# A change to a kernel

A Trainium2 kernel in raw Bass. Each change is traced through the code before it is run; then its result is given, and at the end why.

## The inputs

From the reference program:

~~~python
D_MODEL = 1024
BATCH = 1
SEQ = 512
DEPTH = 2
HEAD_DIM = 64
GROUP_HEADS = 4
GROUP_WIDTH = GROUP_HEADS * HEAD_DIM
N_GROUPS = 4
D_MIX = N_GROUPS * GROUP_WIDTH
NSA_HEADS = GROUP_HEADS
GDN_HEADS = GROUP_HEADS
MLSTM_HEADS = GROUP_HEADS
CMP_STRIDE = 16
CMP_BLOCK = 2 * CMP_STRIDE
CMP_HIDDEN = 256
SLC_BLOCK = 64
N_SLC = 16
N_LOCAL_SLC = 2
WINDOW = 512
Q_BLOCK = 128
FORCE = 1e6
N_BUCKETS = 32
MAX_DISTANCE = 128
SC_WIDTH = 3
GDN_CONV = 4
GDN_CHUNK = 64
MLSTM_CHUNK = 64
D_FF = 2816
N_SUBLAYERS = 3
EPS = 1e-6
D_IN = sum(s for _, s in IN_LAYOUT)
D_MIX_2 = D_MODEL
D_SGU = D_MIX_2 // 2
SGU_GROUPS = 4
SGU_GROUP_DIM = D_SGU // SGU_GROUPS
CHUNK = 128
D_ATTN = D_MIX_2 - D_SGU
N_HEADS = 4
HEAD_DIM_2 = D_ATTN // N_HEADS // 2
V_HEAD_DIM = 2 * HEAD_DIM_2
ROT_DIM = HEAD_DIM_2 // 4
ROPE_THETA = 500000.0
CONV_WIDTH = 3
D_IN_2 = 2 * D_SGU + 3 * D_ATTN
_first_inputs = second_inputs
_narrow_inputs = second_inputs
_drawn_inputs = setup_inputs
def setup_inputs(seed=0):
    out = dict(first_inputs(seed))
    for name, value in second_inputs(seed + 1).items():
        if name != "x":
            out[name + "_2"] = value
    return out
def setup_inputs(seed=0):
    import zlib
    import numpy as np
    out = dict(_drawn_inputs(seed))
    spreads = {}
    factors = {'q_norm_g': 8.0,
     'k_norm_g': 8.0,
     'gdn_norm_g': 8.0,
     'mlstm_norm_g': 8.0,
     'mix_norm_g': 2.828,
     'lambda_q1_2': 4.917,
     'lambda_k1_2': 3.483}
    for name, (base, spread) in spreads.items():
        noise = np.random.default_rng([zlib.crc32(name.encode()), seed]).standard_normal(out[name].shape)
        drawn = base * np.exp(spread * noise) if base else spread * noise
        out[name] = jnp.asarray(drawn.astype(out[name].dtype))
    for name, factor in factors.items():
        out[name] = (out[name] * factor).astype(out[name].dtype)
    return out
~~~

## The kernel

This version passes the check below. Parts that the changes do not touch are left out, as marked.

~~~python
from contextlib import ExitStack
import numpy as np
import concourse.bass as bass
from concourse import mybir
F32 = mybir.dt.float32
F32R = mybir.dt.float32r
I32 = mybir.dt.int32
ALU = mybir.AluOpType
ACT = mybir.ActivationFunctionType
AX = mybir.AxisListType
P = 128
T = 512
TT = T // P
D = 1024
KT = D // P
L = 2
FF = 2816
FT = FF // P
KH = FT // 2
EPS = 1e-6
NMOD = 9 * KT
N_NEXT = 3 * KT
# ... lines 23 to 25 left out
U_DN1 = U_UP1 + 2 * FT
U_IN = U_DN1 + 2 * KT
N_IN = 30
C_UNITS = 8
N_MIX = N_IN + C_UNITS
U_OUT = U_IN + N_MIX
U_UP2 = U_OUT + KT
# ... lines 33 to 48 left out
V_IN = 0
N_IN2 = 20
V_OUT = V_IN + N_IN2
V_UP = V_OUT + KT
# ... lines 53 to 70 left out
K_BE, K_GC, K_A, K_M, NCOL = 12, 16, 20, 24, 28
# ... lines 72 to 91 left out
    at = {}
# ... lines 93 to 161 left out
    at = {}
# ... lines 163 to 187 left out
X_ID, X_ONE, X_BO, X_CM, X_CMT, X_SA, X_CS, X_SG, X_EPS = 0, P, 2 * P, 3 * P, 4 * P, 5 * P, 5 * P + 4, 5 * P + 32, 5 * P + 33
# ... lines 189 to 191 left out
X_ROT = X_TRI + P
# ... lines 193 to 201 stand in the diff
# ... lines 202 to 204 left out
    "c_xu": 20, "c_zp": 24, "c_pu": 24, "c_u": 2, "c_uc": 2, "c_w": 2, "c_wc": 2, "c_wp": 3, "c_vn": 8,
# ... lines 206 to 219 stand in the diff
    return 2 * (u + 1) - (u + 1) // TT
# ... lines 221 to 310 left out
def build(nc, a, out):
    ctx = ExitStack()
    with ctx:
# ... lines 314 to 325 left out
        xT = place("xT", [P, KT, T])
        hH = place("hH", [P, KT, T], F32R)
        hL = place("hL", [P, KT, T], F32R)
        gH = place("gH", [P, FT, T], F32R)
        gL = place("gL", [P, FT, T], F32R)
        wR = [place(f"wR{i}", [P, KH, P]) for i in range(2)]
        wH = [place(f"wH{i}", [P, KH, P], F32R) for i in range(2)]
        wL = [place(f"wL{i}", [P, KH, P], F32R) for i in range(2)]
# ... lines 334 to 337 left out
        third = [place(f"third{i}", [P, KT, P], F32R) for i in range(2)]
        sumsq = place("sumsq", [P, T])
        sqt = place("sqt", [P, T])
        rstd = place("rstd", [P, T])
        xn = place("xn", [P, 2, T])
        hf = place("hf", [P, 2, T])
# ... lines 344 to 346 left out
        cst = place("cst", [P, X_END])
        pars = [place(f"par{i}", [P, max(C_END1, E_END)]) for i in range(2)]
        par = pars[0]
        mod = place("mod", [P, NMOD + N_NEXT])
        modA = place("modA", [P, 3 * KT])
        gate = place("gate", [P, 3 * KT])
# ... lines 353 to 360 left out
        pm = place("pm", [P, 2 * FT, T], at=o_g)
# ... lines 362 to 380 left out
        COL = pmv("COL", 33.5, [P, TT, NCOL])
        EM = pmv("EM", 33.75, [P, TT, H])
        EGC = pmv("EGC", 33.78125, [P, TT, H])
        NGC = pmv("NGC", 33.8125, [P, TT, H])
# ... lines 385 to 433 left out
        MX = place("MX", [P, 12], at=o_s + 1088 + 256)
# ... lines 435 to 474 left out
        ident = cst[:, X_ID:X_ID + P]
        ones = cst[:, X_ONE:X_ONE + P]
# ... lines 477 to 481 left out
        eps = cst[:, X_EPS:X_EPS + 1]
        eps64 = cst[:, X_E64:X_E64 + 1]
        bank = [ctx.enter_context(nc.psum_tensor(f"bank{i}", [P, 512], F32)) for i in range(8)]
# ... lines 485 to 488 left out
        S = Names()
        layer_sems = []
        names = {}
        def sem(name, layered=True):
            s = ctx.enter_context(nc.semaphore(name))
            if layered:
                layer_sems.append(s)
                names[s.num] = name
            return s
        S.const_in = sem("const_in", False)
        S.x_in = sem("x_in", False)
        S.x_turned = sem("x_turned", False)
        S.x_copied = sem("x_copied", False)
        S.tab_in = sem("tab_in", False)
        S.tab_set = sem("tab_set", False)
        S.bias_ps = sem("bias_ps", False)
        S.bias_sb = sem("bias_sb", False)
        S.bias_out = sem("bias_out", False)
        S.skew_in = sem("skew_in", False)
        S.bm_ps = sem("bm_ps", False)
        S.bm_set = sem("bm_set", False)
        S.cb_set = sem("cb_set", False)
        S.fin = sem("fin", False)
        S.stored0 = sem("stored0", False)
        S.stored1 = sem("stored1", False)
        S.pos_in = sem("pos_in", False)
# ... lines 515 to 520 stand in the diff
        S.ada0_in2 = sem("ada0_in2", False)
        S.ada0_done = sem("ada0_done", False)
        S.w_in0 = sem("w_in0")
        S.w_in1 = sem("w_in1")
        S.w_hi = sem("w_hi")
        S.w_lo = sem("w_lo")
        S.w_used = sem("w_used")
        S.sil = sem("sil")
        S.g_mul = sem("g_mul")
# ... lines 530 to 535 stand in the diff
        S.ada_in2 = sem("ada_in2")
        S.ada_in3 = sem("ada_in3")
        S.ada_sum = sem("ada_sum")
        S.ada_done = sem("ada_done")
        S.mod_set = sem("mod_set")
        S.pool = sem("pool")
        S.sumsq = sem("sumsq")
        S.ms = sem("ms")
# ... lines 544 to 550 stand in the diff
        S.mixc_in1 = sem("mixc_in1")
        S.mixc_in2 = sem("mixc_in2")
        S.mixc_in3 = sem("mixc_in3")
        S.pm = sem("pm")
        S.cv = sem("cv")
        S.conv_silu = sem("conv_silu")
        S.g_sig = sem("g_sig")
        S.sm_v = sem("sm_v")
        S.sm_a = sem("sm_a")
        S.ar_ps = sem("ar_ps")
        S.colp = sem("colp")
        S.b_pool = sem("b_pool")
        S.b_cv = sem("b_cv")
        S.b_ss = sem("b_ss")
        S.b_rs = sem("b_rs")
        S.n_sq = sem("n_sq")
        S.n_ss = sem("n_ss")
        S.n_rs = sem("n_rs")
        S.n_out = sem("n_out")
        S.d_nmp = sem("d_nmp")
        S.d_nm = sem("d_nm")
        S.d_vt = sem("d_vt")
        S.d_vd = sem("d_vd")
        S.d_one = sem("d_one")
        S.d_s = sem("d_s")
        S.d_wd = sem("d_wd")
        S.d_wt = sem("d_wt")
        S.d_nd = sem("d_nd")
        S.d_post = sem("d_post")
        S.d_sv = sem("d_sv")
        S.o_sq = sem("o_sq")
        S.o_v = sem("o_v")
        S.o_rs = sem("o_rs")
        S.o_t = sem("o_t")
        S.c_kt = sem("c_kt")
        S.c_v1 = sem("c_v1")
        S.c_vt = sem("c_vt")
        S.c_a = sem("c_a")
        S.c_bp = sem("c_bp")
        S.c_gp = sem("c_gp")
        S.c_grp = sem("c_grp")
        S.c_v2 = sem("c_v2")
        S.c_kk = sem("c_kk")
        S.c_kq = sem("c_kq")
        S.c_qd = sem("c_qd")
        S.c_xt = sem("c_xt")
        S.c_nk = sem("c_nk")
        S.c_z = sem("c_z")
        S.c_zc = sem("c_zc")
        S.c_xz = sem("c_xz")
        S.c_xu = sem("c_xu")
        S.c_zp = sem("c_zp")
        S.c_pu = sem("c_pu")
        S.c_u = sem("c_u")
        S.c_uc = sem("c_uc")
        S.c_w = sem("c_w")
        S.c_wc = sem("c_wc")
        S.c_wp = sem("c_wp")
        S.c_vn = sem("c_vn")
        S.c_o = sem("c_o")
        S.c_od = sem("c_od")
        S.c_sp = sem("c_sp")
        S.c_st = sem("c_st")
        S.a_x2 = sem("a_x2")
        S.a_x2h = sem("a_x2h")
        S.a_x2l = sem("a_x2l")
        S.a_v = sem("a_v")
        S.a_hid = sem("a_hid")
        S.a_v6 = sem("a_v6")
        S.a_yc = sem("a_yc")
        S.a_he = sem("a_he")
        S.a_kc = sem("a_kc")
        S.a_kcs = sem("a_kcs")
        S.a_kcr = sem("a_kcr")
        S.a_vt = sem("a_vt")
        S.a_cl = sem("a_cl")
        S.a_cv = sem("a_cv")
        S.a_ce = sem("a_ce")
        S.a_ct = sem("a_ct")
        S.a_ctc = sem("a_ctc")
        S.a_co = sem("a_co")
        S.a_s = sem("a_s")
        S.a_l = sem("a_l")
        S.a_nm = sem("a_nm")
        S.a_e = sem("a_e")
        S.a_t = sem("a_t")
        S.a_tc = sem("a_tc")
        S.a_pv = sem("a_pv")
        S.a_yv = sem("a_yv")
        S.y_hi = sem("y_hi")
        S.y_lo = sem("y_lo")
        S.w_in = [S.w_in0, S.w_in1]
        S.ws_in = S.ada_in0
        S.bs_in = S.ada_in1
        S.ws_set = S.b_pool
        S.lam_v = S.b_cv
        S.lam_ps = S.b_ss
        S.lam_e = S.b_rs
        S.gelu = S.conv_silu
        S.rot_ps = S.c_kt
        S.rot_cos = S.c_qd
        S.rot_sin = S.c_v1
        S.rot_x = S.c_v2
        S.va_t = S.d_vt
        S.va_sb = S.d_vd
        S.vg_t = S.c_vt
        S.vg_sb = S.c_a
        S.mixed = S.c_u
        S.mix_b = S.c_uc
        S.mix_y = S.c_w
        S.s_ps = S.a_s
        S.s_max = S.a_l
        S.s_neg = S.a_nm
        S.s_exp = S.a_e
# ... lines 665 to 683 left out
        def at(s, n):
            return base[s.num] + n
        block = ctx.enter_context(nc.Block())
        @block.sync
        def _(sp):
# ... lines 689 to 709 left out
            def unit(u, src, tiles, n, first=False):
# ... lines 711 to 718 stand in the diff
                def tiles(t, parity, wait=True):
                    if wait:
                        sp.wait_ge(S.ada_done, at(S.ada_done, done + t - 1))
# ... lines 722 to 726 left out
                def turn(t, parity, ada):
                    for n in range(2):
                        unit(ubase + 2 * t + n, w[l, 2 * t + n], KT, n)
                    if ada:
# ... lines 731 to 736 stand in the diff
                    for e in range(2):
# ... lines 738 to 740 left out
            def layer1(l):
# ... lines 742 to 748 left out
                sp.wait_ge(S.w_used, at(S.w_used, U_DN1 + 2 * KT))
                sp.dma_start(RS[64:72, :], a["c_rs"]).then_inc(S.mixc_in1, 16)
# ... lines 751 to 756 stand in the diff
                stream(U_OUT, KT, a["w_out"], l, KT)
                stream_ada(U_UP2, a["ffn2_w13"], a["ada_w2"], l, 2, ADA2, ADA1)
# ... lines 759 to 768 left out
            def layer2(l):
                if l:
# ... lines 771 to 779 stand in the diff
            for l in range(L):
# ... lines 781 to 788 left out
        def _(act):
            def hi(u, count, tiles, n, first=False):
                act.wait_ge(S.w_in[n], at(S.w_in[n], 16 * count))
                if not first:
                    act.wait_ge(S.w_used, at(S.w_used, u - 1))
                act.activation(wH[n][:, 0:tiles, :], wR[n][:, 0:tiles, :], ACT.Copy).then_inc(S.w_hi, 1)
# ... lines 795 to 800 stand in the diff
                def turn(i, tiles):
                    if later(i):
                        hi_ahead(ubase, i, 0, tiles)
                    act.wait_ge(S.w_used, at(S.w_used, ubase + 2 * i + 1))
                    if later(at(S.g_mul, gbase + i)):
                        act.wait_ge(S.g_mul, at(S.g_mul, gbase + i))
                    act.activation(sil[:, :], bank[0][:, :], ACT.Silu).then_inc(S.sil, 1)
                    hi_ahead(ubase, i, 1, tiles)
# ... lines 809 to 813 left out
            def plain(ubase, pairs, tiles, next_tiles, ahead=0, between=None):
                if ahead:
                    hi_ahead(ubase, 0, 1, tiles)
                with act.Fori(ahead, pairs - 1) as i:
                    for n in range(2):
                        hi_ahead(ubase, i, n, tiles)
# ... lines 820 to 837 stand in the diff
                    if start and k == 2:
                        for b in range(2):
# ... lines 840 to 849 stand in the diff
                logs[0] += 1
                act.wait_ge(S.ln, at(S.ln, logs[0]))
                act.activation(dst, dst, ACT.Exp, scale=-0.5).then_inc(out, 1)
# ... lines 853 to 866 left out
            def weights_d(u):
# ... lines 868 to 871 left out
                act.activation(WT_[:, u % 2, j * P:(j + 1) * P], WD[:, u % 2, :], ACT.Exp,
                               bias=COL[:, j, K_A + h:K_A + h + 1]).then_inc(S.d_wt, 1)
                if j < TT - 1:
                    act.activation(WT_[:, u % 2, (j + 1) * P:], NM[h][:, (j + 1) * P:], ACT.Exp,
                                   bias=COL[:, j, K_A + h:K_A + h + 1]).then_inc(S.d_wt, 1)
            def softmax_a(n, h):
# ... lines 878 to 885 left out
                if n < 2 * TT and h == H - 1:
                    act.wait_ge(S.a_nm, at(S.a_nm, n + 1))
                    w = (i + 1) * P
                    for g in range(H):
                        act.activation(LL[b][:, g, 0:w], LL[b][:, g, 0:w], ACT.Exp,
                                       bias=MX[:, 4 * (b + 1) + g:4 * (b + 1) + g + 1],
# ... lines 892 to 957 left out
            def mix_c():
# ... lines 959 to 965 left out
                for h in range(H):
                    act.wait_ge(S.c_v1, at(S.c_v1, n_c_tmp(h + 1)))
                    for t in range(TT):
                        act.activation(SEG[h][:, t, :], TMP[h % 2][:, t, :], ACT.Exp,
                                       bias=NGC[:, t, h:h + 1]).then_inc(S.c_a, 1)
# ... lines 971 to 995 left out
            def mix_out():
# ... lines 997 to 999 left out
                for k, tile in enumerate(Y_TILES):
                    act.activation(hH[:, k, :], pm[:, tile, :], ACT.Copy).then_inc(S.y_hi, 1)
# ... lines 1002 to 1023 stand in the diff
                act.wait_ge(S.trig_v, 19)
# ... lines 1025 to 1101 left out
            def up2(ubase, next_tiles):
# ... lines 1103 to 1106 left out
                def turn(i, tiles):
                    if later(i):
                        hi_ahead(ubase, i, 0, tiles)
                    act.wait_ge(S.w_used, at(S.w_used, ubase + 2 * i + 1))
                    act.wait_ge(S.g_mul, at(S.g_mul, i))
                    last_tap(i, 0)
                    act.wait_ge(S.f_conv, at(S.f_conv, 4 * i + 2))
                    act.activation(sil[:, :], xn[:, 0, :], ACT.Silu).then_inc(S.sil, 1)
                    act.wait_ge(S.w_used, at(S.w_used, ubase + 2 * i + 2))
                    last_tap(i, 1)
                    hi_ahead(ubase, i, 1, tiles)
                act.preload_act_table(ACT.Silu)
                turn(0, KT)
                with act.Fori(1, FT - 1) as i:
                    turn(i, KT)
# ... lines 1122 to 1143 stand in the diff
            for k in range(KT):
                dve.wait_ge(S.x_turned, k + 1)
                dve.tensor_copy(xT[:, k, :], bank[k][:, :]).then_inc(S.x_copied, 1)
# ... lines 1147 to 1174 left out
            def lo_third(u):
                dve.wait_ge(S.w_hi, at(S.w_hi, u + 1))
                dve.tensor_tensor(third[1][:, :, :], wR[0][:, 0:KT, :], third[0][:, :, :].bitcast(F32),
                                  ALU.subtract).then_inc(S.w_lo, 1)
            def lo(u, tiles, n):
                dve.wait_ge(S.w_hi, at(S.w_hi, u + 1))
                dve.tensor_tensor(wL[n][:, 0:tiles, :], wR[n][:, 0:tiles, :], wH[n][:, 0:tiles, :].bitcast(F32),
                                  ALU.subtract).then_inc(S.w_lo, 1)
            def up(ubase, gbase, next_tiles, turns, done):
# ... lines 1184 to 1190 left out
                def turn(i, tiles):
                    if later(i):
                        lo(ubase + 2 * i + 2, tiles, 0)
                    dve.wait_ge(S.sil, at(S.sil, gbase + i + 1))
                    dve.wait_ge(S.w_used, at(S.w_used, ubase + 2 * i + 2))
                    dve.tensor_tensor(gf[:, :], bank[1][:, :], sil[:, :], ALU.mult).then_inc(S.g_mul, 1)
                    dve.wait_ge(S.g_mul, at(S.g_mul, gbase + i + 1))
                    dve.tensor_copy(gH[:, i, :], gf[:, :]).then_inc(S.g_hi, 1)
                    dve.wait_ge(S.g_hi, at(S.g_hi, gbase + i + 1))
                    dve.tensor_tensor(gL[:, i, :], gf[:, :], gH[:, i, :].bitcast(F32), ALU.subtract).then_inc(S.g_lo, 1)
                    lo(ubase + 2 * i + 3, tiles, 1)
# ... lines 1202 to 1208 left out
                dve.wait_ge(S.ada_done, at(S.ada_done, done + turns))
                with dve.Fori(turns, FT - 1) as i:
                    turn(i, KT)
                turn(FT - 1, next_tiles)
# ... lines 1213 to 1227 stand in the diff
                        between(2 * j + n)
                with dve.Fori(2 if between else 0, KT // 2 - 1) as j:
# ... lines 1230 to 1236 stand in the diff
                        if n or later(i):
                            lo(ubase + 2 * i + n + 2, tiles, n)
                        dve.wait_ge(S.w_used, at(S.w_used, ubase + 2 * i + n + 1))
                        if bcol is None:
                            dve.tensor_copy(pm[:, 2 * i + n, :], bank[n][:, :]).then_inc(S.pm, 1)
                        else:
                            dve.tensor_scalar(pm[:, 2 * i + n, :], bank[n][:, :], par[:, bass.ds(bcol + 2 * i + n, 1)], None,
                                              ALU.add).then_inc(S.pm, 1)
                turn(0, KT)
# ... lines 1246 to 1281 stand in the diff
                if d == 0:
# ... lines 1283 to 1672 left out
            def scaled(s, done):
                dve.scalar_tensor_tensor(modA[:, s * KT:(s + 1) * KT], mod[:, (3 * s + 1) * KT:(3 * s + 2) * KT], 1.0,
                                         col(C_NORM + s * KT, KT), ALU.add, ALU.mult).then_inc(S.mod_set, 1)
                if s < 2:
                    set_gate(s)
                dve.wait_ge(S.mod_set, at(S.mod_set, done + (2 if s < 2 else 1)))
# ... lines 1679 to 1687 left out
            def prepare2(l):
# ... lines 1689 to 1691 left out
                if l == 0:
                    dve.memset(mod[:, 0:4 * KT], 0.0)
                    dve.memset(gate[:, 0:2 * KT], 1.0).then_inc(S.flat, 1)
                    dve.wait_ge(S.flat, 1)
                dve.wait_ge(S.mod_set, at(S.mod_set, 1))
# ... lines 1697 to 1715 stand in the diff
                dve.wait_ge(S.mod_set, at(S.mod_set, 8))
                set_gate(2)
                dve.wait_ge(S.mod_set, at(S.mod_set, 9))
                def ahead():
                    if l < L - 1:
                        prepare1(l + 1)
                    else:
                        prepare2(0)
                    begin(l)
# ... lines 1725 to 1881 left out
            def up2(ubase, next_tiles):
# ... lines 1883 to 1889 left out
                def turn(i, tiles):
                    if later(i):
                        lo(ubase + 2 * i + 2, tiles, 0)
                    taps(i, 0)
                    taps(i, 1)
                    dve.wait_ge(S.sil, at(S.sil, i + 1))
                    dve.tensor_tensor(gf[:, :], xn[:, 1, :], sil[:, :], ALU.mult).then_inc(S.g_mul, 1)
                    lo(ubase + 2 * i + 3, tiles, 1)
                    dve.wait_ge(S.g_mul, at(S.g_mul, i + 1))
                    dve.tensor_copy(gH[:, i, :], gf[:, :]).then_inc(S.g_hi, 1)
                    dve.wait_ge(S.g_hi, at(S.g_hi, i + 1))
                    dve.tensor_tensor(gL[:, i, :], gf[:, :], gH[:, i, :].bitcast(F32), ALU.subtract).then_inc(S.g_lo, 1)
# ... lines 1902 to 1904 left out
                turn(FT - 1, next_tiles)
            def layer2(l):
# ... lines 1907 to 1913 stand in the diff
                    begin(L + l)
                down(V_DN, 1, KT if l < L - 1 else 0, ahead if l < L - 1 else None)
            for l in range(L):
                begin(L + l)
# ... lines 1918 to 1924 stand in the diff
# ... lines 1925 to 1930 left out
        def _(pool):
            pool.wait_ge(S.x_copied, KT)
            def square_sum(xbase, n):
                c = (2 * KT - 3) * n
                for m in range(KT - 1):
# ... lines 1936 to 1938 left out
                    pool.tensor_tensor(dst[:, :], xT[:, m, :], xT[:, m, :], ALU.mult).then_inc(S.pool, 1)
                    if m:
                        pool.wait_ge(S.pool, at(S.pool, c + 2 * m))
# ... lines 1942 to 1947 stand in the diff
# ... lines 1948 to 1976 left out
            def mix_c():
# ... lines 1978 to 1992 left out
                for k in range(1, 7):
# ... lines 1994 to 2004 stand in the diff
            def y_square(h):
                pool.wait_ge(S.s_y, at(S.s_y, 4 * h + 4))
                o = YD[:, :, h * P:(h + 1) * P]
# ... lines 2008 to 2013 stand in the diff
# ... lines 2014 to 2022 left out
# ... lines 2023 to 2028 stand in the diff
# ... lines 2029 to 2031 left out
        def _(pe):
# ... lines 2033 to 2076 left out
            def up(ubase, gbase, ready):
                def turn(i, third=False):
                    pe.wait_ge(S.w_lo, at(S.w_lo, ubase + 2 * i + 1))
                    pe.wait_ge(S.sil, at(S.sil, gbase + i))
                    if third:
                        products_third(bank[0][:, :])
                    else:
                        products(bank[0][:, :], 0, KT, hH, hL, 0, True, True)
                    pe.wait_ge(S.w_lo, at(S.w_lo, ubase + 2 * i + 2))
# ... lines 2086 to 2091 stand in the diff
            def down(ubase, xbase, gdone):
                def tile(m, b):
                    for n in range(2):
                        pe.wait_ge(S.w_lo, at(S.w_lo, ubase + 2 * m + n + 1))
                        if isinstance(m, int) and m == 0:
                            pe.wait_ge(S.g_lo, at(S.g_lo, gdone - (0 if n else KH)))
                        if n == 0 and later(at(S.x_new, xbase + m - 1)):
                            pe.wait_ge(S.x_new, at(S.x_new, xbase + m - 1))
                        products(bank[b][:, :], n, KH, gH, gL, n * KH, n == 0, n == 1)
                for n in range(2):
                    tile(n, 2 + n)
                with pe.Fori(1, KT // 2) as j:
                    for n in range(2):
                        tile(2 * j + n, 2 + n)
            def project(ubase, pairs, out_sem, obase, ready):
                def turn(i, third=False):
                    for n in range(2):
                        pe.wait_ge(S.w_lo, at(S.w_lo, ubase + 2 * i + n + 1))
                        pe.wait_ge(out_sem, at(out_sem, obase + 2 * i + n - 1))
                        if third and n == 0:
                            products_third(bank[n][:, :])
                        else:
                            products(bank[n][:, :], n, KT, hH, hL, 0, True, True)
                first_two(ubase, ready)
# ... lines 2116 to 2126 stand in the diff
                    pe.matmul(o, wL[n][:, k, :], hH[:, k, :], start=False, stop=False)
                    mm = pe.matmul(o, wH[n][:, k, :], hL[:, k, :], start=False, stop=k == KT - 1)
                if q == 3:
                    mm.then_inc(S.w_used, 1)
# ... lines 2131 to 2299 left out
            def steps(p, q):
                for s in PLACE.get((p, q), ()):
# ... lines 2302 to 2307 stand in the diff
                    if p in UNIT:
# ... lines 2309 to 2399 left out
            def mix_c_scan():
# ... lines 2401 to 2418 left out
                for t in range(TT):
# ... lines 2420 to 2440 left out
                    if t == 0:
                        head_out(1, YA, 0)
                        for j in range(2):
                            pe.wait_ge(S.b_pool, at(S.b_pool, n_b_sq(j + 1)))
                            mm = pe.matmul(bank[2][:, :], ones, pm[:, PB_C + j, :], start=j == 0, stop=j == 1)
# ... lines 2446 to 2452 stand in the diff
                mixers_in((S.h_lo, KT))
# ... lines 2454 to 2543 left out
            def steps2(p, q):
                for s in PLACE2.get((p, q), ()):
# ... lines 2546 to 2551 stand in the diff
                    pe.wait_ge(S.pm, at(S.pm, p - 1))
# ... lines 2553 to 2559 left out
            def up2(ubase, ready):
                def turn(i, third=False):
                    for half in range(2):
                        pe.wait_ge(S.w_lo, at(S.w_lo, ubase + 2 * i + half + 1))
                        pe.wait_ge(S.f_conv, at(S.f_conv, 4 * i - 2 + 2 * half))
                        if third and half == 0:
                            products_third(bank[half][:, :])
# ... lines 2567 to 2572 stand in the diff
            def layer2(l):
# ... lines 2574 to 2579 left out
            for l in range(L):
# ... lines 2581 to 2587 stand in the diff
                    n = t * KT + k
# ... lines 2589 to 2657 left out
def layout(inputs):
# ... lines 2659 to 2664 left out
    pairs = lambda w: col_tiles(w, KT).reshape(L, 2, FT, P, KT, P).transpose(0, 2, 1, 3, 4, 5).reshape(L, 2 * FT, P, KT, P)
# ... lines 2666 to 2721 left out
~~~

## The check

Each version is built for the chip and then run in the instruction-level simulator with its race detector on. The run must end, and the outputs must be finite and agree with the reference within bounds. A version can fail by a data race, a semaphore race, a deadlock, NaN or inf, wrong values, a read of memory that it has not written, or a refusal by the build. The simulator fills memory that was never written with NaN and refuses most reads of bytes that still belong to an earlier tile.

## Change 1, to the kernel above

~~~diff
--- before.py
+++ after.py
@@ -193,9 +193,13 @@
 X_IF = X_ROT + P
 X_I2 = X_IF + 1
 X_END = X_I2 + 32
+WARM = 4
+W2 = T // 2
+HALVES = (slice(0, W2), slice(W2, T))
+MS_BANK = (6, 5)
 FIRST_COUNTS = {"w_in0": 1328, "w_in1": 1328, "w_hi": 166, "w_lo": 166, "w_used": 166, "sil": 44, "g_mul": 44, "g_hi": 44,
     "g_lo": 44, "x_new": 24, "ada_in0": 288, "ada_in1": 288, "ada_in2": 288, "ada_in3": 288, "ada_sum": 72,
-    "ada_done": 36, "mod_set": 9, "pool": 39, "sumsq": 3, "ms": 3, "ln": 16, "rstd": 3, "last_sq": 3, "hf": 24,
+    "ada_done": 36, "mod_set": 9, "pool": 39, "sumsq": 3, "ms": 6, "ln": 19, "rstd": 6, "last_sq": 6, "hf": 24,
     "h_hi": 24, "h_lo": 24, "mixc_in0": 16, "mixc_in1": 16, "mixc_in2": 16, "mixc_in3": 16, "pm": 30, "cv": 24,
     "conv_silu": 6, "g_sig": 2, "sm_v": 9, "sm_a": 5, "ar_ps": 1, "colp": 1, "b_pool": 6, "b_cv": 6, "b_ss": 1,
     "b_rs": 1, "n_sq": 8, "n_ss": 8, "n_rs": 8, "n_out": 10, "d_nmp": 4, "d_nm": 4, "d_vt": 2, "d_vd": 2,
@@ -206,14 +210,14 @@
     "c_o": 4, "c_od": 4, "c_sp": 3, "c_st": 12, "a_x2": 10, "a_x2h": 2, "a_x2l": 2, "a_v": 15, "a_hid": 1,
     "a_v6": 1, "a_yc": 4, "a_he": 1, "a_kc": 2, "a_kcs": 1, "a_kcr": 1, "a_vt": 1, "a_cl": 1, "a_cv": 8,
     "a_ce": 1, "a_ct": 1, "a_ctc": 1, "a_co": 2, "a_s": 32, "a_l": 32, "a_nm": 8, "a_e": 32, "a_t": 32,
-    "a_tc": 32, "a_pv": 32, "a_yv": 20, "y_hi": 8, "y_lo": 8}
+    "a_tc": 32, "a_pv": 32, "a_yv": 20, "y_hi": 8, "y_lo": 8, "x_half": 3, "hf_a": 3, "h_hi_a": 3}
 SECOND_COUNTS = {"w_in0": 704, "w_in1": 704, "w_hi": 88, "w_lo": 88, "w_used": 88, "sil": 22, "g_mul": 22, "g_hi": 22,
-    "g_lo": 22, "x_new": 16, "ada_in0": 16, "ada_in1": 16, "mod_set": 1, "pool": 26, "sumsq": 2, "ms": 2,
-    "ln": 10, "rstd": 2, "last_sq": 2, "hf": 16, "h_hi": 16, "h_lo": 16, "pm": 20, "conv_silu": 8, "b_pool": 1,
+    "g_lo": 22, "x_new": 16, "ada_in0": 16, "ada_in1": 16, "mod_set": 1, "pool": 26, "sumsq": 2, "ms": 4,
+    "ln": 12, "rstd": 4, "last_sq": 4, "hf": 16, "h_hi": 16, "h_lo": 16, "pm": 20, "conv_silu": 8, "b_pool": 1,
     "b_cv": 3, "b_ss": 1, "b_rs": 1, "n_sq": 4, "n_ss": 4, "n_rs": 4, "n_out": 4, "d_vt": 4, "d_vd": 4,
     "o_sq": 4, "o_v": 12, "o_rs": 4, "o_t": 4, "c_kt": 8, "c_v1": 8, "c_vt": 4, "c_a": 4, "c_v2": 8, "c_qd": 8,
     "c_z": 44, "c_xu": 88, "c_u": 4, "c_uc": 4, "c_w": 4, "a_v": 32, "a_cv": 16, "a_s": 32, "a_l": 32,
-    "a_nm": 16, "a_e": 32, "a_t": 16, "a_tc": 16, "a_pv": 16, "a_yv": 16, "y_hi": 8, "y_lo": 8}
+    "a_nm": 16, "a_e": 32, "a_t": 16, "a_tc": 16, "a_pv": 16, "a_yv": 16, "y_hi": 8, "y_lo": 8, "x_half": 2, "hf_a": 2, "h_hi_a": 2}
 def later(i):
     return not isinstance(i, int) or i > 0
 def wt_count(u):
@@ -515,6 +519,8 @@
         S.trig_v = sem("trig_v", False)
         S.trig_a = sem("trig_a", False)
         S.flat = sem("flat", False)
+        S.t_hi = sem("t_hi", False)
+        S.t_lo = sem("t_lo", False)
         S.cond = sem("cond", False)
         S.ada0_in0 = sem("ada0_in0", False)
         S.ada0_in1 = sem("ada0_in1", False)
@@ -530,6 +536,7 @@
         S.g_hi = sem("g_hi")
         S.g_lo = sem("g_lo")
         S.x_new = sem("x_new")
+        S.x_half = sem("x_half")
         S.par_in = sem("par_in", False)
         S.ada_in0 = sem("ada_in0")
         S.ada_in1 = sem("ada_in1")
@@ -544,7 +551,9 @@
         S.ln = sem("ln")
         S.rstd = sem("rstd")
         S.last_sq = sem("last_sq")
+        S.hf_a = sem("hf_a")
         S.hf = sem("hf")
+        S.h_hi_a = sem("h_hi_a")
         S.h_hi = sem("h_hi")
         S.h_lo = sem("h_lo")
         S.mixc_in0 = sem("mixc_in0")
@@ -711,8 +720,16 @@
                 if not first:
                     sp.wait_ge(S.w_lo, at(S.w_lo, u - 1))
                 sp.dma_start(wR[n][:, 0:tiles, :], src).then_inc(S.w_in[n], 16)
-            def stream(ubase, count, w, l, tiles):
-                with sp.Fori(0, count // 2) as i:
+            thirds = [0]
+            def third_split():
+                thirds[0] += 1
+                sp.wait_ge(S.t_lo, thirds[0])
+            def stream(ubase, count, w, l, tiles, third=False):
+                if third:
+                    for u in range(4):
+                        unit(ubase + u, w[l, u], tiles, u % 2)
+                    third_split()
+                with sp.Fori(2 if third else 0, count // 2) as i:
                     for n in range(2):
                         unit(ubase + 2 * i + n, w[l, 2 * i + n], tiles, n)
             def stream_ada(ubase, w, aw, l, norm, turns, done):
@@ -731,6 +748,8 @@
                         tiles(t, parity)
                 turn(1, 1, False)
                 sp.wait_ge(S.h_lo, at(S.h_lo, KT * (norm + 1)))
+                if ubase or l:
+                    third_split()
                 tiles(0, 0, False)
                 tiles(1, 1, False)
                 with sp.Fori(1, turns // 2) as i:
@@ -751,6 +770,7 @@
                 sp.dma_start(LM[:, :, :], a["c_lm"]).then_inc(S.mixc_in0, 16)
                 sp.dma_start(w2k[:, :, :], a["w2k"][l]).then_inc(S.mixc_in2, 16)
                 sp.dma_start(w2v[:, :, :], a["w2v"][l]).then_inc(S.mixc_in3, 16)
+                third_split()
                 with sp.Fori(2, N_MIX // 2) as i:
                     for n in range(2):
                         unit(U_IN + 2 * i + n, a["w_mix"][l, 2 * i + n], KT, n)
@@ -771,9 +791,9 @@
                     sp.wait_ge(S.mix_b, at(S.mix_b, 0))
                 sp.dma_start(WS[:, :, :], a["sgu_w"][l]).then_inc(S.ws_in, 16)
                 sp.dma_start(BS[:, :, :], bc(a["sgu_b"][l], [P, 4, P])).then_inc(S.bs_in, 16)
-                stream(V_IN, N_IN2, a["w_in2"], l, KT)
+                stream(V_IN, N_IN2, a["w_in2"], l, KT, True)
                 stream(V_OUT, KT, a["w_out2"], l, KT)
-                stream(V_UP, 2 * FT, a["w_up"], l, KT)
+                stream(V_UP, 2 * FT, a["w_up"], l, KT, True)
                 if l < L - 1:
                     sp.dma_start(pars[(L + l + 1) % 2][:, 0:E_END], a["par2"][l + 1]).then_inc(S.par_in, 16)
                 stream(V_DN, 2 * KT, a["w_down"], l, KH)
@@ -795,6 +815,10 @@
             def hi_third(u):
                 act.wait_ge(S.w_in[0], at(S.w_in[0], 16 * (u // 2 + 1)))
                 act.activation(third[0][:, :, :], wR[0][:, 0:KT, :], ACT.Copy).then_inc(S.w_hi, 1)
+            def seam_third(u):
+                log_exp()
+                act.wait_ge(S.w_in[0], at(S.w_in[0], 16 * (u // 2 + 1)))
+                act.activation(third[0][:, :, :], wR[0][:, 0:KT, :], ACT.Copy).then_inc(S.t_hi, 1)
             def hi_ahead(ubase, i, n, tiles):
                 hi(ubase + 2 * i + n + 2, ubase // 2 + i + 2, tiles, n)
             def up(ubase, gbase, next_tiles):
@@ -820,18 +844,30 @@
                 if between:
                     between()
                 if next_tiles:
-                    for n in range(2):
-                        hi_ahead(ubase, pairs - 1, n, next_tiles)
+                    hi_ahead(ubase, pairs - 1, 0, next_tiles)
             def log_exp():
                 act.preload_act_table_set("natural_log_exp_and_others")
-            def norm(n, sub, u=2, start=False):
-                if start:
-                    log_exp()
-                if not start:
-                    hi_third(u)
-                act.wait_ge(S.ms, at(S.ms, n + 1))
-                inverse_root(rstd[:, :], bank[6][:, :], 1.0 / D, eps, S.rstd)
-                for k in range(KT):
+            def last_square(n, xnew):
+                for e, c in enumerate(HALVES):
+                    if e:
+                        act.wait_ge(S.x_new, at(S.x_new, xnew))
+                    else:
+                        act.wait_ge(S.x_half, at(S.x_half, n))
+                    act.activation(sqt[:, c], xT[:, KT - 1, c], ACT.Square).then_inc(S.last_sq, 1)
+            def last_norm(n):
+                for e, c in enumerate(HALVES):
+                    act.wait_ge(S.ms, at(S.ms, 2 * n + e + 1))
+                    inverse_root(rstd[:, c], bank[MS_BANK[e]][:, 0:W2], 1.0 / D, eps, S.rstd)
+            def norm(n, sub, start=False):
+                last_norm(n)
+                for e, c in enumerate(HALVES):
+                    if e:
+                        act.wait_ge(S.hf, at(S.hf, KT * n + 1))
+                    else:
+                        act.wait_ge(S.hf_a, at(S.hf_a, n + 1))
+                    act.activation(hH[:, 0, c], hf[:, 0, c], ACT.Identity,
+                                   bias=mod[:, 3 * sub * KT:3 * sub * KT + 1]).then_inc(S.h_hi if e else S.h_hi_a, 1)
+                for k in range(1, KT):
                     act.wait_ge(S.hf, at(S.hf, KT * n + k + 1))
                     act.activation(hH[:, k, :], hf[:, k % 2, :], ACT.Identity,
                                    bias=mod[:, 3 * sub * KT + k:3 * sub * KT + k + 1]).then_inc(S.h_hi, 1)
@@ -840,10 +876,6 @@
                             hi(b, 1, KT, b, True)
                 if start:
                     hi_third(2)
-            def last_square(xnew):
-                log_exp()
-                act.wait_ge(S.x_new, at(S.x_new, xnew))
-                act.activation(sqt[:, :], xT[:, KT - 1, :], ACT.Square).then_inc(S.last_sq, 1)
             logs = [0]
             def inverse_root(dst, src, scale, bias, out):
                 act.activation(dst, src, ACT.Ln, bias=bias, scale=scale).then_inc(S.ln, 1)
@@ -1002,22 +1034,26 @@
             act.wait_ge(S.const_in, 32)
             act.activation(cond[:, :], cond[:, :], ACT.Silu).then_inc(S.cond, 1)
             act.wait_ge(S.x_copied, KT)
-            act.activation(sqt[:, :], xT[:, KT - 1, :], ACT.Square).then_inc(S.last_sq, 1)
+            act.activation(sqt[:, :], xT[:, KT - 1, :], ACT.Square).then_inc(S.last_sq, 2)
+            log_exp()
             def layer1(l):
                 logs[0] = 0
                 if l:
-                    last_square(0)
-                norm(0, 0, start=l == 0)
+                    seam_third(2)
+                    last_square(0, 0)
+                norm(0, 0, l == 0)
                 up(U_UP1, 0, KH)
                 plain(U_DN1, KT, KH, KT)
-                last_square(KT)
-                norm(1, 1, U_IN + 2)
+                seam_third(U_IN + 2)
+                last_square(1, KT)
+                norm(1, 1)
                 mixers_in()
                 mix_c()
                 mix_out()
                 plain(U_OUT, KT // 2, KT, KT, 1)
-                last_square(2 * KT)
-                norm(2, 2, U_UP2 + 2)
+                seam_third(U_UP2 + 2)
+                last_square(2, 2 * KT)
+                norm(2, 2)
                 up(U_UP2, FT, KH)
                 plain(U_DN2, KT, KH, KT, 0, rotations if l == L - 1 else None)
             def rotations():
@@ -1122,22 +1158,23 @@
                 turn(FT - 1, next_tiles)
             def layer2(l):
                 logs[0] = 0
-                last_square(0)
+                seam_third(2)
+                last_square(0, 0)
                 norm(0, 0)
                 mixers2()
                 plain(V_OUT, KT // 2, KT, KT, 1)
-                last_square(KT)
-                norm(1, 1, V_UP + 2)
+                seam_third(V_UP + 2)
+                last_square(1, KT)
+                norm(1, 1)
                 up2(V_UP, KH)
                 plain(V_DN, KT, KH, KT if l < L - 1 else 0)
             for l in range(L):
                 begin(L + l)
                 layer2(l)
             begin(2 * L)
-            logs[0] = 0
-            last_square(0)
-            act.wait_ge(S.ms, at(S.ms, 1))
-            inverse_root(rstd[:, :], bank[6][:, :], 1.0 / D, eps, S.rstd)
+            log_exp()
+            last_square(0, 0)
+            last_norm(0)
         @block.vector
         def _(dve):
             dve.memset(tab[:, :], MASKED).then_inc(S.tab_set, 1)
@@ -1213,15 +1250,31 @@
             def add_to_x(m, b, sub):
                 dve.scalar_tensor_tensor(xT[:, m, :], bank[b][:, :], gate[:, bass.ds(sub * KT + m, 1)],
                                          xT[:, m, :], ALU.mult, ALU.add).then_inc(S.x_new, 1)
+            def add_last(b, sub):
+                for e, c in enumerate(HALVES):
+                    dve.scalar_tensor_tensor(xT[:, KT - 1, c], bank[b][:, c], gate[:, sub * KT + KT - 1:sub * KT + KT],
+                                             xT[:, KT - 1, c], ALU.mult, ALU.add).then_inc(S.x_new if e else S.x_half, 1)
+            def split_second(u):
+                dve.wait_ge(S.w_in[1], at(S.w_in[1], 16 * (u // 2 + 1)))
+                dve.tensor_copy(wH[1][:, 0:KT, :], wR[1][:, 0:KT, :]).then_inc(S.w_hi, 2)
+                dve.wait_ge(S.w_hi, at(S.w_hi, u + 2))
+                dve.tensor_tensor(wL[1][:, 0:KT, :], wR[1][:, 0:KT, :], wH[1][:, 0:KT, :].bitcast(F32),
+                                  ALU.subtract).then_inc(S.w_lo, 2)
             def down(ubase, sub, next_tiles, ahead=None, between=None):
-                def tile(m, b, tiles, ahead=None):
-                    if tiles:
-                        for n in range(2):
-                            lo(ubase + 2 * m + 2 + n, tiles, n)
+                def tile(m, b, tiles):
+                    for n in range(2):
+                        lo(ubase + 2 * m + 2 + n, tiles, n)
+                    dve.wait_ge(S.w_used, at(S.w_used, ubase + 2 * m + 2))
+                    add_to_x(m, b, sub)
+                def last():
+                    if next_tiles:
+                        lo(ubase + 2 * KT, next_tiles, 0)
                     if ahead:
                         ahead()
-                    dve.wait_ge(S.w_used, at(S.w_used, ubase + 2 * m + 2))
-                    add_to_x(m, b, sub)
+                    dve.wait_ge(S.w_used, at(S.w_used, ubase + 2 * KT))
+                    add_last(3, sub)
+                    if next_tiles:
+                        split_second(ubase + 2 * KT + 1)
                 for j in range(2 if between else 0):
                     for n in range(2):
                         tile(2 * j + n, 2 + n, KH)
@@ -1230,7 +1283,7 @@
                     for n in range(2):
                         tile(2 * j + n, 2 + n, KH)
                 tile(KT - 2, 2, KH)
-                tile(KT - 1, 3, next_tiles, ahead)
+                last()
             def project_in(ubase, count, bcol, next_tiles):
                 def turn(i, tiles):
                     for n in range(2):
@@ -1246,36 +1299,50 @@
                 with dve.Fori(1, count // 2 - 1) as i:
                     turn(i, KT)
                 turn(count // 2 - 1, next_tiles)
-            def project_out(ubase, sub, next_tiles):
-                def turn(i, tiles):
+            def project_out(ubase, sub, next_tiles, ahead=None):
+                def turn(i):
                     for n in range(2):
-                        if tiles and (n or later(i)):
-                            lo(ubase + 2 * i + n + 2, tiles, n)
+                        if n or later(i):
+                            lo(ubase + 2 * i + n + 2, KT, n)
                         dve.wait_ge(S.w_used, at(S.w_used, ubase + 2 * i + n + 1))
                         add_to_x(2 * i + n, n, sub)
-                turn(0, KT)
+                turn(0)
                 with dve.Fori(1, KT // 2 - 1) as i:
-                    turn(i, KT)
-                turn(KT // 2 - 1, next_tiles)
-            def norm(n, sub, u=2, start=False):
-                def low(k):
-                    dve.wait_ge(S.h_hi, at(S.h_hi, KT * n + k + 1))
-                    dve.scalar_tensor_tensor(hL[:, k, :], hf[:, k % 2, :], mod[:, 3 * sub * KT + k:3 * sub * KT + k + 1],
-                                             hH[:, k, :].bitcast(F32), ALU.add, ALU.subtract).then_inc(S.h_lo, 1)
-                if not start:
-                    lo_third(u)
-                dve.wait_ge(S.rstd, at(S.rstd, n + 1))
-                for k in range(KT):
-                    if k >= 2:
-                        dve.wait_ge(S.h_lo, at(S.h_lo, KT * n + k - 1))
-                    dve.scalar_tensor_tensor(hf[:, k % 2, :], xT[:, k, :], modA[:, sub * KT + k:sub * KT + k + 1], rstd[:, :],
-                                             ALU.mult, ALU.mult).then_inc(S.hf, 1)
-                    if k:
-                        low(k - 1)
+                    turn(i)
+                lo(ubase + KT, next_tiles, 0)
+                dve.wait_ge(S.w_used, at(S.w_used, ubase + KT - 1))
+                add_to_x(KT - 2, 0, sub)
+                if ahead:
+                    ahead()
+                dve.wait_ge(S.w_used, at(S.w_used, ubase + KT))
+                add_last(1, sub)
+                split_second(ubase + KT + 1)
+            def norm(n, sub, start=False):
+                def high(k, c=slice(0, T), sem=S.hf):
+                    dve.scalar_tensor_tensor(hf[:, k % 2, c], xT[:, k, c], modA[:, sub * KT + k:sub * KT + k + 1], rstd[:, c],
+                                             ALU.mult, ALU.mult).then_inc(sem, 1)
+                def low(k, c=slice(0, T)):
+                    return dve.scalar_tensor_tensor(hL[:, k, c], hf[:, k % 2, c],
+                                                    mod[:, 3 * sub * KT + k:3 * sub * KT + k + 1],
+                                                    hH[:, k, c].bitcast(F32), ALU.add, ALU.subtract)
+                for e, c in enumerate(HALVES):
+                    dve.wait_ge(S.rstd, at(S.rstd, 2 * n + e + 1))
+                    high(0, c, S.hf if e else S.hf_a)
+                dve.wait_ge(S.h_hi_a, at(S.h_hi_a, n + 1))
+                low(0, HALVES[0])
+                dve.wait_ge(S.h_hi, at(S.h_hi, KT * n + 1))
+                low(0, HALVES[1]).then_inc(S.h_lo, 1)
+                for k in range(1, KT + 1):
+                    if k < KT:
+                        if k >= 2:
+                            dve.wait_ge(S.h_lo, at(S.h_lo, KT * n + k - 1))
+                        high(k)
+                    if k > 1:
+                        dve.wait_ge(S.h_hi, at(S.h_hi, KT * n + k))
+                        low(k - 1).then_inc(S.h_lo, 1)
                     if start and k == 2:
                         for b in range(2):
                             lo(b, KT, b)
-                low(KT - 1)
                 if start:
                     lo_third(2)
             def conv(dst, src, wcol, taps, sem, n, d):
@@ -1697,19 +1764,17 @@
             def layer1(l):
                 if l == 0:
                     prepare1(0)
-                norm(0, 0, start=l == 0)
+                norm(0, 0, l == 0)
                 up(U_UP1, 0, KH, ADA1, 0)
                 c = slice(N_NEXT, 8 * KT)
                 dve.tensor_tensor(mod[:, c], mod[:, c], par[:, C_ADAB + N_NEXT:C_ADAB + 8 * KT], ALU.add).then_inc(S.mod_set, 1)
-                down(U_DN1, 0, KT)
-                scaled(1, 4)
-                norm(1, 1, U_IN + 2)
+                down(U_DN1, 0, KT, lambda: scaled(1, 4))
+                norm(1, 1)
                 mixers_in()
                 mix_c()
                 mix_out()
-                project_out(U_OUT, 1, KT)
-                scaled(2, 6)
-                norm(2, 2, U_UP2 + 2)
+                project_out(U_OUT, 1, KT, lambda: scaled(2, 6))
+                norm(2, 2)
                 up(U_UP2, FT, KH, ADA2, ADA1)
                 c = slice(8 * KT, NMOD)
                 dve.tensor_tensor(mod[:, c], mod[:, c], par[:, C_ADAB + 8 * KT:C_ADAB + NMOD], ALU.add).then_inc(S.mod_set, 1)
@@ -1907,7 +1972,7 @@
                 norm(0, 0)
                 mixers2()
                 project_out(V_OUT, 0, KT)
-                norm(1, 1, V_UP + 2)
+                norm(1, 1)
                 up2(V_UP, KH)
                 def ahead():
                     prepare2(l + 1)
@@ -1918,7 +1983,7 @@
                 layer2(l)
             e_fin = col(E_FIN, KT)
             begin(2 * L)
-            dve.wait_ge(S.rstd, at(S.rstd, 1))
+            dve.wait_ge(S.rstd, at(S.rstd, 2))
             for k in range(KT):
                 dve.scalar_tensor_tensor(xT[:, k, :], xT[:, k, :], e_fin[:, k:k + 1], rstd[:, :], ALU.mult,
                                          ALU.mult).then_inc(S.x_new, 1)
@@ -1942,6 +2007,12 @@
                         pool.tensor_tensor(sumsq[:, :], sumsq[:, :], rstd[:, :], ALU.add).then_inc(S.pool, 1)
                         pool.wait_ge(S.pool, at(S.pool, c + 2 * m + 1))
                 pool.sem_inc(S.sumsq, 1)
+            thirds = [0]
+            def lo_third():
+                thirds[0] += 1
+                pool.wait_ge(S.t_hi, thirds[0])
+                pool.tensor_tensor(third[1][:, :, :], wR[0][:, 0:KT, :], third[0][:, :, :].bitcast(F32),
+                                   ALU.subtract).then_inc(S.t_lo, 1)
             def mixers_in():
                 pool.wait_ge(S.pm, at(S.pm, 1))
                 pool.memset(VD[:, :, :, HD:HD + 1], 1.0).then_inc(S.d_one, 1)
@@ -1994,11 +2065,15 @@
                     level(k)
             def layer1(l):
                 square_sum(-KT if l else None, 0)
+                if l:
+                    lo_third()
                 square_sum(0, 1)
+                lo_third()
                 mixers_in()
                 mix_c()
                 head_out(2, S.c_od, TT)
                 square_sum(KT, 2)
+                lo_third()
             for l in range(L):
                 begin(l)
                 layer1(l)
@@ -2008,6 +2083,7 @@
                 pool.tensor_tensor(YDQ[:, :, h * P:(h + 1) * P], o, o, ALU.mult).then_inc(S.o_sq, 1)
             def layer2(l):
                 square_sum(-KT, 0)
+                lo_third()
                 pool.wait_ge(S.ws_in, at(S.ws_in, 16))
                 pool.tensor_tensor(WS[:, :, :], WS[:, :, :], bc(tri.unsqueeze(1), [P, 4, P]), ALU.mult).then_inc(S.ws_set, 1)
                 for g in range(4):
@@ -2023,6 +2099,7 @@
                 for h in range(1, 4):
                     y_square(h)
                 square_sum(0, 1)
+                lo_third()
             for l in range(L):
                 begin(L + l)
                 layer2(l)
@@ -2086,6 +2163,7 @@
                     pe.wait_ge(S.g_mul, at(S.g_mul, gbase + i))
                     products(bank[1][:, :], 1, KT, hH, hL, 0, True, True)
                 first_two(ubase, ready)
+                third_ready()
                 turn(1, True)
                 with pe.Fori(2, FT) as i:
                     turn(i)
@@ -2116,11 +2194,21 @@
                 turn(1, True)
                 with pe.Fori(2, pairs) as i:
                     turn(i)
-            def mean_square(n):
+            thirds = [0]
+            def third_ready():
+                if thirds[0]:
+                    pe.wait_ge(S.t_lo, thirds[0])
+            def mean_square(n, seam=True):
                 pe.wait_ge(S.sumsq, at(S.sumsq, n + 1))
-                pe.matmul(bank[6][:, :], ones, sumsq[:, :], start=True, stop=False)
-                pe.wait_ge(S.last_sq, at(S.last_sq, n + 1))
-                pe.matmul(bank[6][:, :], ones, sqt[:, :], start=False, stop=True).then_inc(S.ms, 1)
+                for e, c in enumerate(HALVES):
+                    pe.matmul(bank[MS_BANK[e]][:, 0:W2], ones, sumsq[:, c], start=True, stop=False)
+                for e, c in enumerate(HALVES):
+                    pe.wait_ge(S.last_sq, at(S.last_sq, 2 * n + e + 1))
+                    pe.matmul(bank[MS_BANK[e]][:, 0:W2], ones, sqt[:, c], start=False, stop=True).then_inc(S.ms, 1)
+                if seam:
+                    thirds[0] += 1
+                    for _ in range(WARM):
+                        pe.matmul(bank[7][:, 0:2 * P], ident, cst[:, 0:2 * P], start=True, stop=True)
             def quarter(o, n, q):
                 for k in range(2 * q, 2 * q + 2):
                     pe.matmul(o, wH[n][:, k, :], hH[:, k, :], start=k == 0, stop=False)
@@ -2302,6 +2390,7 @@
                     step(*s)
             def mixers_in(ready):
                 first_two(U_IN, ready)
+                third_ready()
                 steps(1, 3)
                 for p in range(2, N_MIX):
                     pe.wait_ge(S.w_lo, at(S.w_lo, U_IN + p + 1))
@@ -2446,7 +2535,7 @@
                         mm.then_inc(S.b_ss, 1)
                 head_out(2)
             def layer1(l):
-                mean_square(0)
+                mean_square(0, l > 0)
                 up(U_UP1, 0, (S.h_lo, 0))
                 down(U_DN1, 0, FT)
                 mean_square(1)
@@ -2546,6 +2635,7 @@
                     step2(*s)
             def mixers2(ready):
                 first_two(V_IN, ready)
+                third_ready()
                 steps2(1, 3)
                 for p in range(2, N_IN2):
                     pe.wait_ge(S.w_lo, at(S.w_lo, V_IN + p + 1))
@@ -2567,6 +2657,7 @@
                         else:
                             products(bank[half][:, :], half, KT, hH, hL, 0, True, True)
                 first_two(ubase, ready)
+                third_ready()
                 turn(1, True)
                 with pe.Fori(2, FT) as i:
                     turn(i)
@@ -2581,7 +2672,7 @@
                 begin(L + l)
                 layer2(l)
             begin(2 * L)
-            mean_square(0)
+            mean_square(0, False)
             pe.wait_ge(S.x_new, at(S.x_new, KT))
             for t in range(TT):
                 for k in range(KT):
~~~

### Trace

1. The diff in order.
- Constants: `WARM`, `W2` = 256, `HALVES`, `MS_BANK` = (6, 5). Counts of `ms`, `rstd`, `last_sq` double, `ln` becomes 19 and 12. New `x_half`, `hf_a`, `h_hi_a`, `t_hi`, `t_lo`.
- sync: `third_split()` after the four first units of a phase.
- ACT: `seam_third`, `last_square` and `last_norm` in halves, `norm` with tile 0 in halves, initial `last_sq` raised by 2. `plain` prepares one unit instead of two. The final block is rewritten.
- DVE: `add_last`, `split_second`, new `down`/`project_out` tails, `norm` halves, final `rstd` wait of 2.
- Pool: `lo_third`. PE: `third_ready`, halved `mean_square` on banks 6 and 5, warm matmuls on bank 7.

2. Unit accounting at a seam, with N the first unit of the next phase. ACT's `hi` for N brings `w_hi` to N+1. DVE's `lo` waits for N+1. `split_second(N+1)` waits `w_in[1]` at 16*(N//2+1), copies `wR[1]` to `wH[1]`, raises `w_hi` by 2 to N+3, waits for `u + 2` = N+3, then raises `w_lo` by 2 to N+3. Does the copy overwrite `wH[1]` too soon? `dve.wait_ge(S.w_used, at(S.w_used, ubase + 2 * KT))` precedes it, so unit N-1 is consumed. ACT's next `w_hi` increment, for unit N+3, waits `w_used` at N+2, which needs the split. The increments are ordered.

3. Unit N+2 is now reported early by `w_lo` = N+3. Can the sync queue overwrite `wR[0]` with unit N+4 while the third is being read? Its `w_lo` wait is N+3, already met. `third_split()` stands before it in `stream`, in `layer1` and in `stream_ada`, and waits `t_lo`, raised by Pool after it reads `wR[0]`. ACT read it before raising `t_hi`. Closed. PE's `third_ready()` waits `t_lo` before `turn(1, True)` or `steps(1, 3)`. Its count rises once per `mean_square` with `seam` true, as do Pool's and ACT's; the first and the final mean square are excluded, and the `l == 0` start keeps `hi_third(2)` and `lo_third(2)` on `w_hi` and `w_lo`.

4. `third_split` on sync: first layer, l=0: only `norm` 2 and mixers wait, because `if ubase or l` skips `U_UP1` at l=0. For l=1 there are three. Pool has `if l: lo_third()` and two more. The counts agree: 2, 5, then two per second layer, 9.

5. The halves of x. `add_last` writes columns 0..255 and raises `x_half`, then 256..511 and raises `x_new`. In `last_square(1, KT)` the waits are `x_half` 1 and `x_new` KT. In `last_square(2, 2 * KT)` they are 2 and 16. For n=0 the base holds all earlier increments, 3 per first layer and 2 per second. The final mean square uses the same base form. Each half is read after its own write.

6. PSUM. Half 0 goes to bank 6 columns 0..255, half 1 to bank 5. ACT reads bank 6 after `ms` reaches 2n+1 while PE may write bank 5: different banks, so no collision under the Trainium skill's PSUM rules. Warm matmuls write bank 7 with `start=True` and no reader. The last readers of banks 5 and 7 in the mixers lie in omitted lines, so nothing is charged there.

7. `norm` by hand, n=0. `high(0, H0)` waits `rstd` 1 and raises `hf_a` to 1. `high(0, H1)` waits `rstd` 2 and raises `hf` to 1. ACT answers with `h_hi_a` 1 and `h_hi` 1. `low(0, H0)` has no increment; `low(0, H1)` raises `h_lo` to 1, same in-order engine. k=1: `high(1)`, `hf` 2. k=2: waits `h_lo` 1, `high(2)` reuses slot 0, waits `h_hi` 2, `low(1)` gives `h_lo` 2. k=8: only `low(7)`, waits `h_hi` 8, `h_lo` 8. `hf` is 8 and `h_hi` is 8, matching 24 per three norms.

8. `rstd` halves as Pool scratch: does ACT write `rstd` before Pool finishes `sumsq + rstd`? `ms` follows PE's wait on `S.sumsq`, raised after Pool's own wait. Closed.

9. The `ln` count. `inverse_root` does `logs[0] += 1` and then `act.wait_ge(S.ln, at(S.ln, logs[0]))`, with `at` adding the base of the current `begin`. Both `layer1` and `layer2` reset with `logs[0] = 0`. First layer: 19 per table, 16 earlier plus 3. Second: 10 plus 2 is 12. Those agree.

10. The final block. The removed lines are `logs[0] = 0`, `last_square(0)`, the `ms` wait and `inverse_root`. After the unchanged `begin(2 * L)`, the new lines are `log_exp()`, `last_square(0, 0)`, `last_norm(0)`, with `@block.vector` right after. Does anything else zero `logs`? `last_norm` does not, nor do `last_square` and `log_exp`. `logs` is local to the ACT function, and `begin` is used by every engine and stands outside it. At this point `logs[0]` holds the last `layer2` value: at least 4 from its two norms, 12 by the table.

11. Consequence. `begin(2 * L)` moves the base past all 12 increments of the last layer, the same base by which `at(S.ms, 1)` and `rstd` 2 work. In `last_norm(0)`, the Ln on half 0 raises `ln` to base+1. `logs[0]` becomes 13 and ACT waits for base+13. The only producer of `ln` is ACT itself, now blocked. The `Exp` never issues, `rstd` does not rise, and DVE's `dve.wait_ge(S.rstd, at(S.rstd, 2))` never passes, so the final scaling and store never happen.

12. Weighing. The seam handshakes, the halves and the doubled counts close on the printed lines; bank 5 and 7 reuse cannot be settled but shows no fault. The lost reset is certain on every schedule and stops the run at the final norm. The forecast is a hang of ACT on `S.ln`, with DVE, PE and the output behind it.

Verdict before the run: it deadlocks (chance of passing: 3 in 100).

### Result

The version deadlocked.

~~~text
DeadlockException: Deadlock detected!
simulate(): machine quiescent with 55 timeline(s) still parked — deadlock:
  core 0 I-1233: parked on SemWait { wait: SyncWait { sync_type: semaphore, id: 113, ant_name: Some("fin"), wait_mode: sem_ge_imm, wait_value: Some(8), wait_reg: None }, receive_overhead_ns: 0 }
  core 0 I-18087: parked on SemWait { wait: SyncWait { sync_type: semaphore, id: 136, ant_name: Some("x_new"), wait_mode: sem_ge_imm, wait_value: Some(88), wait_reg: None }, receive_overhead_ns: 29 }
~~~

## Trying a fix

Steps 10 and 11 found this. The parked wait for `x_new` 88 fits PE's final `at(S.x_new, KT)`: 2*24 + 2*16 + 8. DVE never supplies those eight, since ACT awaits `ln` 62+13 after raising it to 63. `fin` 8 likely waits on the output behind it.

~~~diff
--- before.py
+++ after.py
@@ -1173,4 +1173,5 @@
                 layer2(l)
             begin(2 * L)
+            logs[0] = 0
             log_exp()
             last_square(0, 0)
~~~

With `logs[0]` back at 0 after `begin(2 * L)`, the two halves wait for `ln` at base+1 and base+2, exactly what their own Ln instructions raise. `rstd` then reaches base+2 and DVE scales `xT`. No semaphore total changes. The hang came at the final norm, so both layers ran through; what remains is the unseen final output and the value comparison, including the reuse of banks 5 and 7. Chance of passing: 93 in 100.

The patched version passed the check.

The pass confirms the cause: with the one reset back, the run ends and the outputs agree with the reference; the patched version was not run on a chip. The patch cures the fault, adds no wait and gives up no part of the change. A reset inside `last_norm` would not do, since each layer calls it more than once under one base. The reading of `fin` rests on left-out lines.

## Why change 1 failed

The deciding rule comes from the code: a wait on a semaphore that only its own queue raises must be reachable by increments issued before it. Before the change, `logs[0] = 0` after the last `begin(2 * L)` kept counter and base in step. A chip would hang too (not run), since the Trainium skill's page on debugging hangs lists unsatisfiable semaphore waits as a cause.

The trace in hindsight. The forecast was right, and by the real cause: step 10 found the lost reset and step 11 followed it to the block.

Step 10 took from omitted lines that `begin` does not reset `logs`; the one-line repair bears that out. Step 9 took 12 from the count table, since the mixer lines that raise `ln` are left out. Step 6 left the reuse of banks 5 and 7 open. The patched version keeps those lines and passes the same check, which settles the doubt for the simulator only.

To carry over. When a change rewrites any block of a queue whose waits come from a Python counter paired with a per-layer semaphore base, check that the counter is reset wherever the base moves, then compute the first wait in absolute numbers.
